# A change to a kernel

A Trainium2 kernel in raw Bass. Each change is traced through the code before it is run; then its result is given, and at the end why.

## The inputs

From the reference program:

~~~python
D_MODEL = 1024
BATCH = 1
SEQ = 256
DEPTH = 1
N_META = 16
D_MIX = D_MODEL
D_HYENA = D_MIX // 2
D_HGRN = D_MIX - D_HYENA
HYENA_ORDER = 2
SHORT_CONV = 3
FILTER_EMB = 33
FILTER_BANDS = (FILTER_EMB - 1) // 2
FILTER_HIDDEN = 64
DECAY_TARGET = 1e-2
FAST_DECAY_PCT = 0.3
SLOW_DECAY_PCT = 1.5
HGRN_HEAD_DIM = 128
HGRN_HEADS = D_HGRN // HGRN_HEAD_DIM
CHUNK = 64
N_GROUPS = 8
EXPERTS_PER_GROUP = 8
N_EXPERTS = N_GROUPS * EXPERTS_PER_GROUP
TOP_K = 2
D_EXPERT = D_MODEL // 2
MOE_BLOCK = 128
D_HYENA_PROJ = (HYENA_ORDER + 1) * D_HYENA
D_HGRN_PROJ = 5 * D_HGRN
D_IN_PROJ = D_HYENA_PROJ + D_HGRN_PROJ
EPS = 1e-6
DEPTH_2 = 2
N_MEM = 256
N_BRANCH = 5
BRANCH_WIDTH = D_MODEL // 2
N_HEADS = 4
HEAD_DIM = BRANCH_WIDTH // N_HEADS
SB_BLOCK = 128
GMLP_BLOCK = 128
GM_GROUPS = 4
CONV_WIDTH = 4
ROPE_BASE = 10000.0
_first_inputs = second_inputs
_narrow_inputs = second_inputs
_drawn_inputs = setup_inputs
def setup_inputs(seed=0):
    out = dict(first_inputs(seed))
    for name, value in second_inputs(seed + 1).items():
        if name != "x":
            out[name + "_2"] = value
    return out
def setup_inputs(seed=0):
    import zlib
    import numpy as np
    out = dict(_drawn_inputs(seed))
    spreads = {}
    factors = {'lb_bwd': 4.615,
     'b_fgate_2': 26.088,
     'hgrn_norm': 3.975,
     'filt_freq': 3.375,
     'hyena_norm': 2.772,
     'norm_ffn': 3.011}
    for name, (base, spread) in spreads.items():
        noise = np.random.default_rng([zlib.crc32(name.encode()), seed]).standard_normal(out[name].shape)
        drawn = base * np.exp(spread * noise) if base else spread * noise
        out[name] = jnp.asarray(drawn.astype(out[name].dtype))
    for name, factor in factors.items():
        out[name] = (out[name] * factor).astype(out[name].dtype)
    return out
~~~

## The kernel

This version passes the check below. Parts that the changes do not touch are left out, as marked.

~~~python
import math
from contextlib import ExitStack
import numpy as np
import concourse.bass as bass
from concourse import mybir
F32 = mybir.dt.float32
I32 = mybir.dt.int32
ALU = mybir.AluOpType
ACT = mybir.ActivationFunctionType
AX = mybir.AxisListType.X
P = 128
D = 1024
KD = D // P
SEQ = 256
META = 16
T = META + SEQ
# ... lines 17 to 27 left out
NE, NG, EPG = 64, 8, 8
CAP = 32
GRP = 4
NGRP = NE // GRP
# ... lines 32 to 59 left out
               ("ml_v",), ("ml_o",), ("ml_z",), ("rt_q", "rt_k"), ("rt_v",), ("gm_u",), ("rt_z", "gm_z")]
MEM_GROUPS = (("mem_k",), ("mem_v",))
ON_TOKENS = ("sb_v", "ml_v", "rt_v", "gm_v")
MERGE_ORDER = (4, 0, 1, 3, 2)
SHARED_W = 28300
class Pack:
    def __init__(self):
        self.parts, self.at, self.n = [], {}, 0
    def add(self, name, a):
        a = np.asarray(a, np.float32)
        full = np.zeros((P, a.shape[1]), np.float32)
        full[: a.shape[0]] = a
        self.at[name] = (self.n, a.shape[1])
        self.parts.append(full)
        self.n += a.shape[1]
    def array(self):
        return np.ascontiguousarray(np.concatenate(self.parts, axis=1))
def tiles_of(a):
    out = np.zeros((3 * P, a.shape[1]), np.float32)
    out[: a.shape[0]] = a
    return out.reshape(3, P, -1).transpose(1, 0, 2).reshape(P, -1)
def shape_constants():
    c = Pack()
    i = np.arange(P)
    c.add("ident", np.eye(P))
    c.add("ones", np.ones((P, P)))
    c.add("before", i[:, None] < i[None, :])
    c.add("notbefore", i[:, None] >= i[None, :])
    c.add("keymask", np.concatenate([i[:, None] < np.arange(SEQ)[None, :], i[:, None] < i[None, :]], axis=1))
    s = np.arange(P)
    t = np.arange(CHH)
    c.add("causal", s[:, None] <= t[None, :])
    c.add("anticausal", s[:, None] >= t[None, :])
    half = HD // 2
    inv = (np.float32(10000.0) ** (-(np.arange(half, dtype=np.float32) / np.float32(half)))).astype(np.float32)
    c.add("inv_freq", np.concatenate([-inv, inv])[:, None])
    c.add("run", np.broadcast_to((np.arange(T) % CHH != 0)[None], (P, T)))
# ... lines 97 to 103 stand in the diff
def layer_constants():
    c = Pack()
    i = np.arange(P)
    earlier = np.zeros((P, SEQ))
    earlier[:, :P] = np.where(i[:, None] <= i[None, :], 0.0, -BIG)
    c.add("causal_neg", earlier)
    lg = np.log(1.0 - 2.0 ** (-5.0 - np.arange(NH)))
    weight = np.zeros((P, NH, 3 * P))
    for at, kt, qs in ((0, 0, np.arange(SEQ)), (SEQ, 1, np.arange(P, SEQ))):
        ks = kt * P + i
        age = qs[None, :] - ks[:, None]
        w = np.where((qs // CH)[None, :] >= (ks // CH)[:, None], np.exp(lg[:, None, None] * np.abs(age)[None]) * SCALE, 0.0)
        weight[:, :, at:at + len(qs)] = w.transpose(1, 0, 2)
    c.add("rt_weight", weight.reshape(P, -1))
    return c
def filter_constants():
    c = Pack()
    th = np.pi * (2 * np.arange(NF) + 1) / (2 * T)
    ang = np.arange(T)[:, None] * th[None, :]
    none = np.zeros((T, NFP - NF))
    c.add("cos", tiles_of(np.concatenate([np.cos(ang), none], axis=1)))
    c.add("sin", tiles_of(np.concatenate([np.sin(ang), none], axis=1)))
    icos, isin = np.cos(ang).T / T, np.sin(ang).T / T
    c.add("icos", np.concatenate([icos[0:P], icos[P:2 * P]], axis=1))
    c.add("isin", np.concatenate([isin[0:P], isin[P:2 * P]], axis=1))
    rest = np.zeros((P, T))
    for i, part in enumerate((icos, isin, -icos, isin)):
        rest[32 * i:32 * i + NF - 2 * P] = part[2 * P:]
    c.add("irest", rest)
    return c
def filter_features():
    c = Pack()
    f = np.float32
    pos = np.arange(T, dtype=f)
    t = (pos / f(T - 1)).astype(f)
    bands = np.linspace(1e-4, 15, 16, dtype=f)
    ang = (f(2.0 * math.pi / T) * pos[:, None] * bands[None, :]).astype(f)
# ... lines 141 to 173 left out
class Chain:
    def __init__(self, eng, sem):
        self.eng, self.sem, self.base, self.n = eng, sem, 0, 0
    def tick(self, ins):
        self.n += 1
        ins.then_inc(self.sem, 1)
    def link(self, ins):
        self.tick(ins)
        self.eng.wait_ge(self.sem, self.base + self.n)
    def turn(self, i, per, start):
        self.base, self.n = start + i * per, 0
# ... lines 185 to 187 left out
    def __init__(self, arena, at=0):
        self.arena, self.at = arena, at
    def take(self, *dims):
        n = int(np.prod(dims))
        v = self.arena[:, self.at:self.at + n]
        self.at += n
        if len(dims) == 2:
            v = v.rearrange("p (a b) -> p a b", b=dims[1])
        elif len(dims) == 3:
            v = v.rearrange("p (a b c) -> p a b c", b=dims[1], c=dims[2])
        return v
# ... lines 199 to 204 left out
def norm_rstd(act, chain, out, total, width, eps, done):
    chain.link(act.activation(out, total, ACT.Ln, bias=eps, scale=1.0 / width))
    act.activation(out, out, ACT.Exp, scale=-0.5).then_inc(done, 1)
def build_program(nc, d, spot):
    with ExitStack() as ctx:
        named = {}
        def sem(name):
            if name not in named:
                named[name] = nc.alloc_semaphore(name)
            return named[name]
        ring = ctx.enter_context(nc.sbuf_tensor("ring", [P, RING, WSLOT], F32))
        arena = ctx.enter_context(nc.sbuf_tensor("arena", [P, SHARED_W], F32))
        rounds = ctx.enter_context(nc.sbuf_tensor("rounds", [P, 2], I32))
        pos_i = ctx.enter_context(nc.sbuf_tensor("pos_i", [P, SEQ], I32))
        ps = ctx.enter_context(nc.psum_tensor("ps", [P, 8, 512], F32))
        lay = Layout(arena)
        n_const = sum(w for _, w in spot["shape"].values())
        const = lay.take(n_const)
        param1 = lay.take(sum(w for _, w in spot["first"].values()))
# ... lines 224 to 227 left out
        w_param2 = sum(w for _, w in spot["layer"].values())
# ... lines 229 to 234 left out
        def P1(name, i=None, rows=P):
            at, w = spot["first"][name]
# ... lines 237 to 251 left out
        def xr(v):
            return v.rearrange("p a b -> p (a b)")
# ... lines 254 to 306 left out
        n_lc = sum(w for _, w in spot["late"].values())
# ... lines 308 to 388 left out
        def layer_unit(sp, u):
            width = 3072 if any(plan.merge_unit <= u < plan.out_unit for plan in plans) else WSLOT
            sp.dma_start(unit_slot(u)[:, 0:width], d["w_layers"][u, :, 0:width]).then_inc(w3_in[u % RING2], 16)
        def layers_sync(sp):
            for u in range(RING2, len(all_ends)):
                job_done(sp, all_ends[u - RING2] - 1)
                layer_unit(sp, u)
            out = d["out"].rearrange("(k p) t -> p k t", p=P)
            for k in range(0, KD, 2):
                sp.wait_ge(sem("x_out"), (LAYERS - 1) * KD + k + 2)
                sp.dma_start(out[:, k:k + 2, :], x_tok[:, k:k + 2, :]).then_inc(sem("out"), 16)
            sp.wait_ge(sem("out"), 16 * KD // 2)
        def layers_pe(pe):
            for plan in plans:
# ... lines 403 to 556 left out
                def head_var(tag, at):
                    w(f"{tag}_sq", NH, NH)
                    for i in range(2):
                        last = pe.matmul(ps[:, at + i, :], mean_of, xr(hn_sq[:, 2 * i:2 * i + 2, :]), start=True, stop=True)
# ... lines 561 to 620 left out
        def layers_act(act):
# ... lines 622 to 624 left out
            for plan in plans:
# ... lines 626 to 628 left out
                def take(name, i, dst, scale=None):
                    j = job(name, i)
                    job_done(act, j)
                    src = ps[:, j % 2, :] if name in ON_TOKENS else ps[:, j % 2, 0:SEQ]
                    if name == "sb_v":
                        scale = pre_col[:, i:i + 1]
                    ins = act.copy(dst, src) if scale is None else act.mul(dst, src, scale)
                    ins.then_inc(sem(f"job_out{j % 2}"), 1)
# ... lines 637 to 649 left out
                for dst, name in ((w_if, "w_if"), (gm_ws, "gm_ws")):
                    act.dma_start(xr(dst), d[name][l]).then_inc(sem("in_layer"), 16)
                act.dma_start(xr(gm_rows), d["gm_rows"][l].partition_broadcast(P)).then_inc(sem("in_rows"), 16)
# ... lines 653 to 704 left out
                for hd in range(NH):
                    take("ml_q", hd, wide[:, hd, 3:3 + SEQ])
                    w("xt_ps", NH, hd + 1)
                    act.copy(xr(xa_t[:, hd % 2]), ps[:, 4 + hd % 2, :]).then_inc(sem("xa_t"), 1)
# ... lines 709 to 722 left out
                for i in range(4):
# ... lines 724 to 726 left out
                    if i == 2:
                        w("ml_rows_out", 16, 16)
                        act.dma_start(xr(ml_all), ml_rows_out[l].rearrange("a b -> (a b)").partition_broadcast(P)).then_inc(sem("in_ml_all"), 16)
# ... lines 730 to 751 left out
                def head_rstd(tag, at):
                    w(f"{tag}_var", 1, 1)
                    link(act.activation(xr(hn_r), ps[:, at:at + 2, :].rearrange("p a b -> p (a b)"), ACT.Ln, bias=eps))
                    act.activation(xr(hn_r), xr(hn_r), ACT.Exp, scale=-0.5).then_inc(sem(f"{tag}_r"), 1)
                unit_evacuated(act, plan, "rt_q")
                unit_evacuated(act, plan, "rt_k")
                for half in range(2):
                    act.dma_start(xr(rt_turned)[64 * half:64 * half + 64, :], rt_qk[64 - 64 * half:128 - 64 * half, :]).then_inc(sem("in_turned"), 16)
# ... lines 760 to 765 left out
                act.activation(xr(gm_u), xr(gm_u), ACT.Gelu_apprx_tanh).then_inc(sem("gm_gelu"), 1)
# ... lines 767 to 790 left out
        def layers_dve(dve):
            vc = Chain(dve, sem("dve_layer_chain"))
            link, tick = vc.link, vc.tick
            link(dve.tensor_scalar(mean_of, ones, 1.0 / P, None, ALU.mult))
            for plan in plans:
# ... lines 796 to 818 left out
                for k in range(1, KD):
                    w("sq_pre", KD, k + 1)
                    ins = dve.tensor_tensor(an[:, 0, :], an[:, 0, :], an[:, k, :], ALU.add)
# ... lines 822 to 840 left out
                tick(dve.memset(gm_st[:, :, 6:8], 0.0))
                tick(dve.bn_aggr(gm_mv[:, 0, :], gm_st[:, 0, 0:6]))
                dve.bn_aggr(gm_mv[:, 1, :], gm_st[:, 1, 0:6]).then_inc(sem("gm_var"), 1)
                w("in_layer", 32, 32)
                tick(dve.memset(gm_ws[CH:P, :, 0:CH], 0.0))
                w("gm_r", 1, 1)
                for m in range(2):
                    link(dve.tensor_scalar(gm_v[:, m, :], gm_v[:, m, :], gm_mv[:, m, 0:1], gm_mv[:, m, 1:2], ALU.subtract, ALU.mult))
# ... lines 849 to 859 left out
                for hd in range(NH):
# ... lines 861 to 863 left out
                    link(dve.tensor_tensor(sb_w, sb_z[:, hd % 2, :], ps[:, 4 + hd % 2, 0:3 * P], ALU.subtract))
# ... lines 865 to 874 left out
                def xa_max(hd):
                    w("xl_ps", NH, hd + 1)
                    mx = xa_s[:, 2 * hd, 0:2]
                    link(dve.tensor_reduce(mx, ps[:, 2 + hd % 2, :].rearrange("p (s m) -> p s m", s=2), AX, ALU.max))
                    dve.tensor_scalar(mx, mx, -SCALE, None, ALU.mult).then_inc(sem("xa_max"), 1)
                def xa_share(hd):
                    w("xa_e", 2 * NH, 2 * hd + 2)
                    sm = xa_s[:, 2 * hd + 1, 0:2]
                    link(dve.reciprocal(sm, sm))
                    p_ = xa_l[:, hd % 2]
                    dve.tensor_tensor(p_, p_, sm.unsqueeze(2).to_broadcast([P, 2, SEQ]), ALU.mult).then_inc(sem("xa_p"), 1)
                def convolve(name, hd):
# ... lines 887 to 890 left out
                    for t in range(1, 4):
                        ins = dve.scalar_tensor_tensor(dst, wide[:, i, t:t + SEQ], P2(l, tap, 4 * t + hd), dst, ALU.mult, ALU.add)
# ... lines 893 to 915 left out
                tick(dve.tensor_tensor(xr(ml_q), xr(ml_q), wide_flat[:, 0:4 * SEQ], ALU.mult))
                link(dve.scalar_tensor_tensor(xr(ml_k), xr(ml_k), SCALE, wide_flat[:, 4 * SEQ:8 * SEQ], ALU.mult, ALU.mult))
                dve.nop().then_inc(sem("ml_qk"), 1)
                def centre_values(name, v, sums, done):
                    for m in range(2):
                        evacuated(dve, job(name, m))
                        heads = v[:, m, :].rearrange("p (h n) -> p h n", h=NH)
                        link(dve.tensor_reduce(sums[:, m, :], heads, AX, ALU.add))
# ... lines 924 to 927 left out
                tick(dve.tensor_scalar(g0, ps[0:4, 2, 0:SEQ], P2(l, "b_i", rows=4), None, ALU.add))
                link(dve.tensor_scalar(g1, ps[FG:FG + 4, 2, 0:SEQ], P2(l, "b_f", rows=4, row=FG), None, ALU.add))
                tick(dve.tensor_tensor(g0, g0, ps[2 * FG:2 * FG + 4, 2, 0:SEQ], ALU.add))
                dve.tensor_tensor(g1, g1, ps[3 * FG:3 * FG + 4, 2, 0:SEQ], ALU.add).then_inc(sem("mg_x"), 1)
                w("mg_l", 1, 1)
                link(dve.scalar_tensor_tensor(g2, g1, 0.0, g2, ALU.min, ALU.subtract))
                link(dve.tensor_tensor_scan(g3, C("zeros", 4), g2, 0.0, ALU.add, ALU.add))
                dve.tensor_tensor(g0, g0, g3, ALU.subtract).then_inc(sem("mg_r"), 1)
                w("mg_r", 2, 1)
                link(dve.tensor_tensor_scan(g4, C("zeros", 4), g0, 0.0, ALU.add, ALU.max))
                tick(dve.tensor_scalar(ml_rows[0:4, 0:SEQ], g4, -1.0, None, ALU.mult))
                dve.scalar_tensor_tensor(ml_rows[0:4, SEQ:2 * SEQ], g4, -1.0, g3, ALU.mult, ALU.subtract).then_inc(sem("mg_r"), 1)
# ... lines 940 to 966 left out
                def head_scale(src, tag, y, done):
                    w(f"{tag}_r", 1, 1)
                    link(dve.tensor_tensor(xr(src), xr(src), xr(hn_r), ALU.mult))
                    dve.tensor_tensor(xr(y), xr(y), xr(src), ALU.mult).then_inc(sem(done), 1)
# ... lines 971 to 973 left out
                for i in range(4):
                    t, qk = (v.rearrange("p (h t) -> p h t", t=SEQ)[:, 2 * i:2 * i + 2, :] for v in (xr(rt_turned), rt_qk))
                    tick(dve.tensor_tensor(t, t, rope[:, 0:1, :].to_broadcast([P, 2, SEQ]), ALU.mult))
# ... lines 977 to 996 left out
                for p in range(PAIRS):
# ... lines 998 to 1009 left out
                    else:
                        dve.nop().then_inc(sem("merged"), 1)
                    w("merged", PAIRS, p + 1)
                    if p == 1:
                        head_scale(rt_q, "rth", y_all[:, 3], "rt_y")
                        w("gm_gelu", 1, 1)
                        evacuated(dve, job("gm_z", 2))
                        evacuated(dve, job("gm_z", 3))
                        dve.tensor_tensor(xr(y_all[:, 2]), xr(y_all[:, 2]), xr(gm_u), ALU.mult).then_inc(sem("gm_y"), 1)
                for i in range(1, KD):
                    w("post_sq", KD, i + 1)
                    ins = dve.tensor_tensor(post_sq[:, 0, :], post_sq[:, 0, :], post_sq[:, i, :], ALU.add)
                    if i < KD - 1:
                        link(ins)
                    else:
                        ins.then_inc(sem("post_sum"), 1)
                w("post_r", 1, 1)
                for k in range(0, KD, 2):
                    tick(dve.scalar_tensor_tensor(post[:, k, :], post[:, k, :], P2(l, "norm_post", k), rstd[:, 0:SEQ], ALU.mult, ALU.mult))
                    link(dve.scalar_tensor_tensor(post[:, k + 1, :], post[:, k + 1, :], P2(l, "norm_post", k + 1), rstd[:, 0:SEQ], ALU.mult, ALU.mult))
                    for i in (k, k + 1):
                        dve.tensor_tensor(x_tok[:, i, :], x_tok[:, i, :], post[:, i, :], ALU.add).then_inc(sem("x_out"), 1)
                w("x_out", KD, KD)
        spectra = m1.take(3, 4, HALF)
        assert m1.at <= SHARED_W, m1.at
        m4 = Layout(filt.rearrange("p a b c -> p (a b c)"))
        zt = m4.take(3, HALF)
        yf = m4.take(3, 2, HALF)
        prod = m4.take(2, HALF)
        assert m4.at <= 3 * 4 * HALF
        m5 = Layout(ring[:, RING - 3, :])
        f_rel, f_cum, f_q, f_kk = (m5.take(2, T) for _ in range(4))
        kd_t = m5.take(NCH - 1, P)
        sc_m = m5.take(2, T)
        states = m5.take(2, (NCH - 1) * P)
        decay = m5.take(2, NCH - 1)
        assert m5.at <= WSLOT
        vt = [m1.take(HALF) for _ in range(NCH - 1)] + [m4.take(HALF)]
        assert m1.at <= SHARED_W and m4.at <= 3 * 4 * HALF
        head_sq, hyena_sq = (spectra[:, i, 0:2, :].rearrange("p a b -> p (a b)").rearrange("p (a b) -> p a b", b=SEQ) for i in range(2))
        def strip_of(n):
            return 4 * UNIT_ORDER[n // 4] + n % 4
        def late_evacuated(eng, n):
# ... lines 1053 to 1059 stand in the diff
        small = e1.take(24, 16)
        onehot = e1.take(2, P)
        weighted = e1.take(2, P)
        xg = e1.take(KD, P)
        back = e1.take(SEQ)
        gate_e = e1.take(FE)
        mid = e1.take(FE)
        mid_t = e1.take(FE // P, P)
        y_slot = e1.take(D)
        router = Layout(arena, free_at).take(KD, NG + NE)
        assert KD * (NG + NE) <= 3 * NF
        tok_col = rstd[:, SEQ:SEQ + 2]
        assert e1.at == free_at + EXPERT_W, e1.at - free_at
        mem_w_at = SHARED_W - 2 * WSLOT
        assert kept_end <= mem_w_at
        mem_w = [arena[:, mem_w_at + i * WSLOT:mem_w_at + (i + 1) * WSLOT] for i in range(2)]
        mem_first = spectra[:, 2, :, :].rearrange("p a b -> p (a b)").rearrange("p (a b) -> p a b", b=SEQ)
        mem_sq = [spectra[:, i, 2:4, :].rearrange("p a b -> p (a b)").rearrange("p (a b) -> p a b", b=SEQ) for i in range(2)]
        out_sq = xr(conv[:, 4:HY, :])[:, 0:KD * SEQ].rearrange("p (a b) -> p a b", b=SEQ)
        x_tok = h[:, :, META:T]
        an = a[:, :, 0:SEQ]
        block_one = ExitStack()
        block = block_one.enter_context(nc.Block())
        m6 = Layout(ring[:, RING - 3, :])
        gained = m6.take(KD, T)
        ones_early = m6.take(P)
        eps_early = m6.take(1)
        sum_sq = m6.take(T)
        def job_evacuated(eng, j):
            eng.wait_ge(sem(f"strip_out{j % 2}"), j // 2 + 1)
        def strip_at(j):
# ... lines 1091 to 1102 stand in the diff
            for u, unit in enumerate(UNIT_ORDER):
                if u == 0:
                    sp.dma_start(fw3[0:64, :, :], d["filt_w3"].rearrange("k (a b) -> k a b", b=HALF)).then_inc(sem("in_w3"), 16)
                    sp.dma_start(xr(window), d["features"][:, T:T + 3 * HALF]).then_inc(sem("in_w3"), 16)
                    continue
                if u >= 3:
                    sp.wait_ge(sem("strip"), 4 * (u - 2))
                sp.dma_start(ring[:, SLOT1[u % 3], :], d["w_first"][unit]).then_inc(sem(f"w1_in{u % 3}"), 16)
                if u == 1:
                    sp.dma_start(const, d["const"]).then_inc(sem("in_const"), 16)
                    sp.dma_start(pos_i[:, :], d["positions"].partition_broadcast(P)).then_inc(sem("in_pos"), 16)
                    for l in range(LAYERS):
                        sp.dma_start(param2[:, l * w_param2:(l + 1) * w_param2], d["param2"][l]).then_inc(sem("in_param2"), 16)
                    sp.dma_start(four, d["fourier"]).then_inc(sem("in_four"), 16)
            def expert_unit(v, g, free):
                s = (v + 2) % RING
                sp.wait_ge(sem("unit_free"), free + v + 1)
                src = d["w_experts"][bass.ds(g * 12 + v, 1), :, :].rearrange("a p n -> (a p) n")
                sp.dma_start(ring[:, s, :], src).then_inc(sem(f"w2_in{s}"), 16)
            for v in range(RING):
                expert_unit(v, 0, 0)
            sp.wait_ge(sem("mem_t0"), KD)
            sp.wait_ge(sem("mem_t1"), KD)
            for i in range(2):
                sp.dma_start(mem_w[i], d["w_mem"][i]).then_inc(sem("in_mem_w"), 16)
            for v in range(RING, 12):
                expert_unit(v, 0, 0)
            for g in range(1, NH + 2):
                for v in range(12):
                    expert_unit(v, g, g * 12)
                if g == NH - 1:
                    sp.wait_ge(sem("mem_ps"), NH)
                    sp.dma_start(mem_w[0], d["w_mem"][2]).then_inc(sem("in_mem_w"), 16)
                if g == NH + 1:
                    sp.wait_ge(sem("mem_ps"), NH + 2)
                    sp.dma_start(mem_w[1], d["w_mem"][3]).then_inc(sem("in_mem_w"), 16)
            sp.wait_ge(sem("rounds"), 1)
            n_rounds = sp.value_load(rounds[0:1, 0:1], min_val=1, max_val=SEQ // CAP)
            with sp.Fori(NH + 2, n_rounds * NGRP) as it:
                g = sp.snap(it % NGRP)
                for v in range(12):
                    expert_unit(v, g, it * 12)
            for u in range(RING2):
                sp.wait_ge(sem("unit_free"), n_rounds * (NGRP * 12) + (SLOT2[u] - 2) % RING + 1)
                layer_unit(sp, u)
        @block.tensor
        def _(pe):
# ... lines 1150 to 1346 left out
            def route(c):
                pe.wait_ge(sem("gained"), c + 1)
                for tt in range(2):
                    last = pe.matmul(ps[:, 2, tt * (NG + NE):(tt + 1) * (NG + NE)], an[:, c, tt * P:(tt + 1) * P], router[:, c, :],
# ... lines 1351 to 1382 left out
            pe.matmul(ps[:, 7, 0:NE], C("before"), chosen[:, 0, :], start=True, stop=True)
            pe.matmul(ps[:, 7, NE:2 * NE], ones, chosen[:, 0, :], start=True, stop=False)
            pe.matmul(ps[:, 7, NE:2 * NE], C("before"), chosen[:, 1, :], start=False, stop=True)
            pe.matmul(ps[:, 7, 2 * NE:3 * NE], ones, chosen[:, 0, :], start=True, stop=False)
            pe.matmul(ps[:, 7, 2 * NE:3 * NE], ones, chosen[:, 1, :], start=False, stop=True).then_inc(sem("slots_ps"), 1)
# ... lines 1388 to 1420 left out
                        tokens = an if l else mem_t0
                        t = mem_w[n // NH].rearrange("p (s k m) -> p s k m", s=4, k=KD)
                        for k in range(KD):
                            if n < NH:
                                last = pe.matmul(ps[:, 6, 0:SEQ], t[:, n, k, :], tokens[:, k, :], start=(k == 0), stop=(k == KD - 1))
                            else:
                                m = n - NH
                                last = pe.matmul(ps[:, 6, :], tokens[:, k, m * P:(m + 1) * P], t[:, :, k, :], start=(k == 0), stop=(k == KD - 1))
                        last.then_inc(sem("mem_ps"), 1)
                pe.wait_ge(sem("mid"), it + 1)
                if mem_job is not None:
                    pe.wait_ge(sem("mem_kv"), mem_job + 1)
                for c in range(FE // P):
                    last = pe.transpose(ps[:, 6, c * P:(c + 1) * P], mid[:, c * P:(c + 1) * P], ident)
                last.then_inc(sem("mid_ps"), 1)
                pe.wait_ge(sem("mid_t"), it + 1)
                for v in range(8, 12):
                    s = (v + 2) % RING
                    if v > 8:
                        scatter(it, v - 9)
                    pe.wait_ge(sem(f"w2_in{s}"), it * 32 + (v // RING + 1) * 16)
                    w = ring[:, s, :].rearrange("p (c e n) -> p c e n", c=4, n=SEQ)
                    q = v - 8
                    for c in range(4):
                        for e in range(GRP):
                            last = pe.matmul(ps[CAP * e:CAP * (e + 1), 2 + q % 2, 0:SEQ], mid_t[:, c, CAP * e:CAP * (e + 1)],
                                             w[:, c, e, :], start=(c == 0), stop=(c == 3))
                    last.then_inc(sem("unit_free"), 1)
                scatter(it, 3)
            for it in range(PEELED):
                expert_group(it, it)
            pe.wait_ge(sem("rounds"), 1)
            n_rounds = pe.value_load(rounds[0:1, 0:1], min_val=1, max_val=SEQ // CAP)
            with pe.Fori(PEELED, n_rounds * NGRP) as it:
                expert_group(it)
        @block.scalar
# ... lines 1457 to 1464 stand in the diff
            act.wait_ge(sem("hid_arg"), 1)
            act.activation(hid[0:64, :], hid[0:64, :], ACT.Sin).then_inc(sem("hid_act"), 1)
            def log_forget(it):
                hd, bwd, b = it // 2, it % 2, it % 2
                act.activation(f_rel[:, b, :], hg[:, 4 + 4 * bwd + hd, :], ACT.Ln, bias=lb[:, bwd, 0, hd:hd + 1],
                               scale=lb[:, bwd, 1, hd:hd + 1]).then_inc(sem("log_f"), 1)
            def scan_exp(it):
                b = it % 2
                act.wait_ge(sem("cum"), it + 1)
                act.activation(f_q[:, b, :], f_rel[:, b, :], ACT.Exp).then_inc(sem("scan_exp"), 1)
                act.activation(f_kk[:, b, :], f_rel[:, b, :], ACT.Exp, scale=-1.0).then_inc(sem("scan_exp"), 1)
                act.activation(decay[:, b, :], decay[:, b, :], ACT.Exp).then_inc(sem("scan_exp"), 1)
            act.wait_ge(sem("hid_arg"), 2)
            act.activation(hid[0:64, :], hid[0:64, :], ACT.Sin).then_inc(sem("hid_act"), 1)
            act.wait_ge(sem("in_const"), 16)
            for n in range(RAW, WOVEN + 1):
                j = strip_of(n)
                if n == 20:
                    act.wait_ge(sem("strip_out0"), 7)
                    log_forget(0)
                if n == 21:
                    scan_exp(0)
                if n == LEAD:
                    for i in range(10):
                        o, ft, part = i // 5, i % 5 // 2, i % 5 % 2
                        act.wait_ge(sem("spectrum_ps"), i + 1)
                        act.copy(spectra[:, ft, 2 * o + part, :], ps[:, 4 + i % 4, :]).then_inc(sem("spectrum"), 1)
                    act.wait_ge(sem("rope_arg"), 1)
                    act.activation(xr(rope), xr(rope), ACT.Sin).then_inc(sem("rope"), 1)
                    act.preload_act_table_set(LN_EXP)
                    act.wait_ge(sem("lb_diff"), 1)
                    act.activation(lb[:, :, 0, :], lb[:, :, 0, :], ACT.Exp).then_inc(sem("lb_exp"), 1)
                act.wait_ge(sem("strip"), n + 1)
                if n == WOVEN:
                    act.wait_ge(sem("convolved"), 5)
                    act.copy(padded[:, j % 4, 1:T + 1], ps[:, 3, 0:T]).then_inc(sem("late_out"), 1)
# ... lines 1501 to 1534 left out
            for it in range(2 * NH):
# ... lines 1536 to 1540 left out
                act.copy(xr(kd_t[0:CHH]), ps[0:CHH, 7, 0:(NCH - 1) * P]).then_inc(sem("keys_t"), 1)
# ... lines 1542 to 1546 left out
                if it == 4:
                    act.wait_ge(sem("yf"), 6)
                    act.dma_start(xr(mem_first), d["mem"]).then_inc(sem("in_mem"), 16)
                    act.dma_start(xr(router), d["router"]).then_inc(sem("in_router"), 16)
# ... lines 1551 to 1585 left out
            act.wait_ge(sem("route_arg"), 1)
            for tt in range(2):
                act.activation(small[:, 4 + tt, 0:8], small[:, 4 + tt, 0:8], ACT.Exp, scale=tok_col[:, tt:tt + 1]).then_inc(sem("route_exp"), 1)
                act.activation(small[:, 14 + tt, 0:1], small[:, 14 + tt, 0:1], ACT.Exp, scale=tok_col[:, tt:tt + 1]).then_inc(sem("route_exp"), 1)
            def expert_group(it, mem_job=None):
# ... lines 1591 to 1602 left out
                act.copy(xr(mid_t), ps[:, 6, :]).then_inc(sem("mid_t"), 1)
            for it in range(PEELED):
                expert_group(it, it)
            act.wait_ge(sem("rounds"), 1)
            n_rounds = act.value_load(rounds[0:1, 0:1], min_val=1, max_val=SEQ // CAP)
            with act.Fori(PEELED, n_rounds * NGRP) as it:
                expert_group(it)
        @block.vector
        def _(dve):
            vc = Chain(dve, sem("dve_chain"))
            link, tick = vc.link, vc.tick
            dve.memset(padded[:, :, 0:1], 0.0)
            dve.memset(padded[:, :, T + 1:T + 2], 0.0).then_inc(sem("edges"), 1)
            def short_conv(j):
                if j < LEAD:
                    job_evacuated(dve, j)
                else:
                    late_evacuated(dve, WOVEN + j - LEAD)
                src = padded[:, j % 4, :]
                y = conv[:, j, :]
                link(dve.tensor_scalar(y, src[:, 0:T], P1("conv_w", j), P1("conv_b", j), ALU.mult, ALU.add))
                link(dve.scalar_tensor_tensor(y, src[:, 1:T + 1], P1("conv_w", HY + j), y, ALU.mult, ALU.add))
                dve.scalar_tensor_tensor(y, src[:, 2:T + 2], P1("conv_w", 2 * HY + j), y, ALU.mult, ALU.add).then_inc(sem("convolved"), 1)
                if j < 4:
                    dve.wait_ge(sem("convolved"), j + 1)
                    dve.nop().then_inc(sem("z"), 1)
            def filter_angle(i):
                dve.wait_ge(sem("hid"), i + 1)
                ph, wr = hid[0:64, :], wrap[0:64, :]
                link(dve.tensor_scalar(ph, ps[0:64, 2, 0:T], P1(f"filt_b{i + 1}", rows=64), P1("filt_freq", rows=64), ALU.add, ALU.mult))
                link(dve.tensor_scalar(wr, ph, 0.5 / math.pi, MAGIC, ALU.mult, ALU.add))
                link(dve.tensor_scalar(wr, wr, -MAGIC, None, ALU.add))
                link(dve.scalar_tensor_tensor(ph, wr, -TWO_PI_HI, ph, ALU.mult, ALU.add))
                link(dve.scalar_tensor_tensor(ph, wr, -TWO_PI_LO, ph, ALU.mult, ALU.add))
                dve.tensor_scalar(ph, ph, math.pi * (1 - 1e-7), -math.pi * (1 - 1e-7), ALU.min, ALU.max).then_inc(sem("hid_arg"), 1)
            def take_raw(j):
                dve.wait_ge(sem("strip"), j + 1)
# ... lines 1640 to 1648 stand in the diff
                ins = dve.tensor_tensor(sum_sq, a[:, 0, :] if k == 1 else sum_sq, a[:, k, :], ALU.add)
                if k < KD - 1:
                    link(ins)
                else:
                    ins.then_inc(sem("sq_mix"), 1)
            filter_angle(0)
            dve.wait_ge(sem("rstd_mix"), 1)
            take_raw(0)
            take_raw(1)
            dve.wait_ge(sem("sq_mix"), 1)
            dve.wait_ge(sem("gained_mix"), KD)
            for k in range(KD):
                dve.tensor_tensor(a[:, k, :], gained[:, k, :], rstd, ALU.mult).then_inc(sem("normed_mix"), 1)
            take_raw(2)
            filter_angle(1)
            take_raw(3)
            dve.wait_ge(sem("in_w3"), 32)
            n = 0
            for tt in range(3):
                for c in range(4):
                    dve.wait_ge(sem("filt_ps"), n + 1)
                    dve.tensor_tensor(filt[0:TW[tt], tt, c, :], ps[0:TW[tt], 4 + n % 4, :], window[0:TW[tt], tt, :], ALU.mult).then_inc(sem("filt"), 1)
                    n += 1
                if tt < 2:
                    short_conv(tt)
            dve.wait_ge(sem("filt"), 12)
            link(dve.memset(filt[0:1, 0, 2:4, :], 0.0))
            for rows, tiles in ((P, slice(0, 2)), (TW[2], slice(2, 3))):
                fwd = filt[0:rows, tiles, 0:2, :].rearrange("p t o n -> p t (o n)")
                bwd = filt[0:rows, tiles, 2:4, :].rearrange("p t o n -> p t (o n)")
                dve.tensor_tensor(bwd, fwd, bwd, ALU.subtract).then_inc(sem("filt_sd"), 1)
                dve.wait_ge(sem("filt_sd"), 1 if rows == P else 3)
                dve.scalar_tensor_tensor(fwd, fwd, 2.0, bwd, ALU.mult, ALU.subtract).then_inc(sem("filt_sd"), 1)
            for j in range(2, LEAD):
                short_conv(j)
            dve.wait_ge(sem("in_pos"), 16)
# ... lines 1685 to 1697 left out
            dve.nop().then_inc(sem("rope_arg"), 1)
            raw = P1("lb").rearrange("p (d r h) -> p d r h", d=2, r=2)
            dve.tensor_tensor(lb[:, :, 0, :], raw[:, :, 1, :], raw[:, :, 0, :], ALU.subtract).then_inc(sem("lb_diff"), 1)
# ... lines 1701 to 1703 left out
            tick(dve.tensor_scalar(lb[:, :, 1, :], lb[:, :, 0, :], -1.0, 1.0, ALU.mult, ALU.add))
            link(dve.tensor_scalar(lb[:, :, 2, :], lb[:, :, 0, :], -1.0, None, ALU.add))
            dve.wait_ge(sem("filt_ps"), 12)
            def conv_stage(n):
# ... lines 1708 to 1712 left out
                elif k < 4:
# ... lines 1714 to 1719 left out
                    t1, t2 = prod[0:w, 0, :], prod[0:w, 1, :]
# ... lines 1721 to 1728 left out
                    tick(dve.tensor_tensor(yc, uc, kc, ALU.mult))
                    tick(dve.tensor_tensor(t1, us, ks, ALU.mult))
                    tick(dve.tensor_tensor(ys, uc, ks, ALU.mult))
                    link(dve.tensor_tensor(t2, us, kc, ALU.mult))
                    tick(dve.tensor_tensor(yc, yc, t1, ALU.subtract))
# ... lines 1734 to 1754 left out
            def decays(it):
# ... lines 1756 to 1764 left out
                link(dve.tensor_tensor(r3, c3, c3[:, :, mid_at:mid_at + 1].to_broadcast([P, NCH, CHH]), ALU.subtract))
                from_chunk, to_chunk = (slice(1, NCH), slice(0, NCH - 1)) if bwd else (slice(0, NCH - 1), slice(1, NCH))
                dve.tensor_tensor(decay[:, b, :], r3[:, from_chunk, end_at], c3[:, to_chunk, mid_at], ALU.add).then_inc(sem("cum"), 1)
            def scan_inputs(it):
                hd, bwd, b = it // 2, it % 2, it % 2
                dve.wait_ge(sem("scan_exp"), 3 * it + 3)
                tick(dve.scalar_tensor_tensor(f_q[:, b, :], hg[:, hd, :], lb[:, bwd, 2, hd:hd + 1], f_q[:, b, :], ALU.mult, ALU.mult))
# ... lines 1772 to 1821 left out
                    if n == 0:
                        link(dve.tensor_scalar(st[:, i, :], u[:, i, :], dec[:, i:i + 1], None, ALU.mult))
                    else:
                        link(dve.tensor_tensor(st[:, i, :], st[:, chunks[n - 1], :], u[:, i, :], ALU.add))
                        ins = dve.tensor_scalar(st[:, i, :], st[:, i, :], dec[:, i:i + 1], None, ALU.mult)
                        if n < NCH - 2:
                            link(ins)
                        else:
                            ins.then_inc(sem("state"), 1)
                if it < 2 * NH - 1:
                    scan_inputs(it + 1)
                between(it, 1)
                if it == 6:
                    head_scale(0)
                    head_scale(1)
            dve.wait_ge(sem("gate"), NH)
            dve.wait_ge(sem("z"), 12)
            dve.wait_ge(sem("rstd_hy"), 1)
            for c in range(4):
                dve.scalar_tensor_tensor(conv[:, c, META:T], conv[:, c, META:T], P1("hyena_norm", c), rstd[:, 0:SEQ], ALU.mult, ALU.mult).then_inc(sem("mixed_hy"), 1)
            save_head(2 * NH - 1)
            head_scale(2)
            head_scale(NH - 1)
            for c in range(KD):
                dve.wait_ge(sem("strip"), STRIPS + ((c | 1) if c < 4 else c) + 1)
                out = ps[:, 4 + c // 2, c % 2 * SEQ:(c % 2 + 1) * SEQ] if c < 4 else ps[:, c % 2, 0:SEQ]
                dve.tensor_tensor(h[:, c, META:T], h[:, c, META:T], out, ALU.add).then_inc(sem(f"strip_out{c % 2}"), 1)
                job_evacuated(dve, WOVEN + c)
                dve.tensor_scalar(an[:, c, :], x_tok[:, c, :], P1("norm_ffn", c), None, ALU.mult).then_inc(sem("gained"), 1)
                if c == 3:
                    dve.wait_ge(sem("rstd_mem"), 1)
                    dve.wait_ge(sem("in_mem"), 16)
                    dve.wait_ge(sem("in_param2"), 16 * LAYERS)
                if 3 <= c < 7:
                    m = mem_first[:, 2 * c - 6:2 * c - 4, :]
                    dve.tensor_tensor(m, m, hn_mem.unsqueeze(1).to_broadcast([P, 2, SEQ]), ALU.mult).then_inc(sem("mem_hat"), 1)
            def sm(i, n=8):
# ... lines 1859 to 1887 stand in the diff
                                            per_expert[:, tt, :].unsqueeze(1).to_broadcast([P, NG, EPG]), ALU.mult)
                    (link if tt else tick)(ins)
            link(dve.tensor_tensor(t1, e1_hot, e2_hot, ALU.add))
            spread(chosen, t1)
            dve.nop().then_inc(sem("chosen"), 1)
            dve.wait_ge(sem("route_exp"), 4)
            link(dve.tensor_reduce(total, sm(2), AX, ALU.add))
            link(dve.tensor_scalar(w1, second, 1.0, None, ALU.add))
            link(dve.tensor_tensor(w1, w1, total, ALU.mult))
            link(dve.reciprocal(w1, w1))
            link(dve.tensor_tensor(w2, w1, second, ALU.mult))
            link(dve.tensor_tensor(e1_hot, e1_hot, bc(w1, 8), ALU.mult))
            link(dve.tensor_tensor(e2_hot, e2_hot, bc(w2, 8), ALU.mult))
            link(dve.tensor_tensor(e1_hot, e1_hot, e2_hot, ALU.add))
            spread(pick, e1_hot)
            dve.wait_ge(sem("slots_ps"), 1)
            link(dve.scalar_tensor_tensor(xr(slot_of), ps[:, 7, 0:2 * NE], 1.0, xr(chosen), ALU.add, ALU.mult))
            link(dve.tensor_scalar(xr(slot_of), xr(slot_of), -1.0, None, ALU.add))
            slots = C("slots").unsqueeze(1).to_broadcast([P, GRP, CAP])
            def hot(tt):
                return onehot[:, tt, :].rearrange("p (e s) -> p e s", e=GRP)
            def of_group(v, tt, g):
                return v[:, tt, bass.ds(g * GRP, GRP)].unsqueeze(2).to_broadcast([P, GRP, CAP])
            tick(dve.tensor_reduce(first[:, 0, :], ps[:, 7, 2 * NE:3 * NE], AX, ALU.max))
            for tt in range(2):
                (link if tt else tick)(dve.tensor_tensor(hot(tt), slots, of_group(slot_of, tt, 0), ALU.is_equal))
            for tt in range(2):
                ins = dve.tensor_tensor(weighted[:, tt, :].rearrange("p (e s) -> p e s", e=GRP), hot(tt), of_group(pick, tt, 0), ALU.mult)
            ins.then_inc(sem("onehot"), 1)
            link(dve.tensor_scalar(first[:, 0, :], first[:, 0, :], 1.0 / CAP, 0.5 - 0.5 / CAP, ALU.mult, ALU.add))
            link(dve.tensor_scalar(first[:, 0, :], first[:, 0, :], MAGIC, -MAGIC, ALU.add, ALU.add))
            dve.tensor_copy(rounds[:, 0:1], first[:, 0, :]).then_inc(sem("rounds"), 1)
            dve.wait_ge(sem("rounds"), 1)
            n_rounds = dve.value_load(rounds[0:1, 0:1], min_val=1, max_val=SEQ // CAP)
            mc = Chain(dve, sem("expert_chain"))
            per = 4
            with dve.Fori(0, n_rounds) as r:
                with dve.Fori(0, NGRP) as g:
# ... lines 1926 to 1929 left out
                    for j in range(2):
                        dve.tensor_copy(xr(xg[:, 4 * j:4 * j + 4, :]), ps[:, 4 + j, :]).then_inc(sem("xg"), 1)
                    for tt in range(2):
                        mc.tick(dve.scalar_tensor_tensor(hot(tt), slots, C("turn")[:, bass.ds(g, 1)], of_group(slot_of, tt, following), ALU.add, ALU.is_equal))
                    dve.wait_ge(mc.sem, mc.base + mc.n)
                    dve.wait_ge(sem("back_ps"), it + 1)
                    for tt in range(2):
                        ins = dve.tensor_tensor(weighted[:, tt, :].rearrange("p (e s) -> p e s", e=GRP), hot(tt), of_group(pick, tt, following), ALU.mult)
# ... lines 1938 to 1958 left out
                dve.tensor_scalar(xr(slot_of), xr(slot_of), -float(CAP), None, ALU.add).then_inc(sem("round_end"), 1)
                dve.wait_ge(sem("round_end"), r + 1)
        block_one.close()
        nc.clear_and_free_semaphores(list(named.values()))
        named.clear()
        nc.all_engine_barrier()
        with nc.Block() as block:
            @block.sync
            def _(sp):
                layers_sync(sp)
# ... lines 1969 to 1991 left out
def layout(a):
    out = {}
    shape, fourier, features, first = shape_constants(), filter_constants(), filter_features(), first_params(a)
    out["const"], out["fourier"], out["features"], out["param1"] = (c.array() for c in (shape, fourier, features, first))
# ... lines 1996 to 2000 left out
    router = np.concatenate([a["w_router_group"][0], a["w_router_expert"][0].reshape(D, NE)], axis=1)
    out["router"] = router.reshape(KD, P, NG + NE).transpose(1, 0, 2).reshape(P, -1)
# ... lines 2003 to 2041 left out
    return out, {"shape": shape.at, "first": first.at, "layer": params[0].at, "late": late.at}
# ... lines 2043 to 2056 left out
~~~

## The check

Each version is built for the chip and then run in the instruction-level simulator with its race detector on. The run must end, and the outputs must be finite and agree with the reference within bounds. A version can fail by a data race, a semaphore race, a deadlock, NaN or inf, wrong values, a read of memory that it has not written, or a refusal by the build. The simulator fills memory that was never written with NaN and refuses most reads of bytes that still belong to an earlier tile.

## Change 1, to the kernel above

~~~diff
--- before.py
+++ after.py
@@ -97,7 +97,7 @@
     c.add("zeros", np.zeros((4, SEQ)))
     c.add("slots", np.broadcast_to(np.arange(CAP)[None], (P, CAP)))
     c.add("turn", np.broadcast_to(CAP * (np.arange(NGRP) == NGRP - 1)[None], (P, NGRP)))
-    c.add("eight", np.broadcast_to(np.arange(8)[None], (P, 8)))
+    c.add("eight", np.broadcast_to(np.arange(8)[None] - 64, (P, 8)))
     c.add("eps", np.full((P, 1), EPS))
     c.add("eps_squared", np.full((P, 1), EPS * EPS))
     return c
@@ -1053,7 +1053,7 @@
             eng.wait_ge(sem("late_out"), n - WOVEN + 1 if n < WOVEN + 4 else 4 + 2 * (n - WOVEN - 3))
         e1 = Layout(arena, free_at)
         xn = e1.take(2, D)
-        logits = e1.take(2, NG + NE)
+        e1.take(2, NG + NE)
         pick = e1.take(2, NE)
         slot_of = e1.take(2, NE)
         chosen = e1.take(2, NE)
@@ -1091,12 +1091,13 @@
             return ps[:, j % 2, 0:T]
         @block.sync
         def _(sp):
-            sp.dma_start(xr(h), d["h"]).then_inc(sem("in_h"), 16)
+            sp.dma_start(xr(h[:, 0:4, :]), d["h"][:, 0:4 * T]).then_inc(sem("in_h0"), 16)
             sp.dma_start(param1, d["param1"]).then_inc(sem("in_param1"), 16)
             first = ring[:, SLOT1[0], :].rearrange("p (s n) -> p s n", s=4)
             for i in range(4):
                 sp.dma_start(first[:, i, :], d["w_first"][UNIT_ORDER[0]][:, i * KD * P:(i + 1) * KD * P]).then_inc(sem(f"w1_raw{i}"), 16)
                 if i == 0:
+                    sp.dma_start(xr(h[:, 4:KD, :]), d["h"][:, 4 * T:KD * T]).then_inc(sem("in_h1"), 16)
                     sp.dma_start(feat[0:33, 0:T], d["features"][0:33, 0:T]).then_inc(sem("in_feat"), 16)
                     sp.dma_start(fw1[0:33, :], d["filt_w1"]).then_inc(sem("in_feat"), 16)
                     sp.dma_start(fw2[0:64, :], d["filt_w2"]).then_inc(sem("in_feat"), 16)
@@ -1457,8 +1458,9 @@
         def _(act):
             ac = Chain(act, sem("act_chain"))
             act.preload_act_table_set(LN_EXP)
-            act.wait_ge(sem("in_h"), 16)
             for k in range(KD):
+                if k % 4 == 0:
+                    act.wait_ge(sem(f"in_h{k // 4}"), 16)
                 act.activation(a[:, k, :], h[:, k, :], ACT.Square).then_inc(sem("squares"), 1)
             act.wait_ge(sem("ss_mix"), 1)
             norm_rstd(act, ac, rstd, ps[:, 3, 0:T], D, eps_early, sem("rstd_mix"))
@@ -1640,9 +1642,10 @@
                 dve.tensor_tensor(padded[:, j, 1:T + 1], strip_at(j), rstd, ALU.mult).then_inc(sem(f"strip_out{j % 2}"), 1)
             tick(dve.memset(ones_early, 1.0))
             link(dve.memset(eps_early, EPS))
-            dve.wait_ge(sem("in_h"), 16)
             dve.wait_ge(sem("in_param1"), 16)
             for k in range(KD):
+                if k % 4 == 0:
+                    dve.wait_ge(sem(f"in_h{k // 4}"), 16)
                 dve.tensor_scalar(gained[:, k, :], h[:, k, :], P1("norm_mix", k), None, ALU.mult).then_inc(sem("gained_mix"), 1)
             for k in range(1, KD):
                 dve.wait_ge(sem("squares"), k + 1)
@@ -1859,29 +1862,32 @@
                 return small[:, 2 * i:2 * i + 2, 0:n]
             def bc(v, n):
                 return v.to_broadcast([P, 2, n])
-            def first_max(values, best, hot, t1):
-                link(dve.tensor_reduce(best, values, AX, ALU.max))
-                link(dve.tensor_tensor(t1, values, bc(best, 8), ALU.is_ge))
-                link(dve.scalar_tensor_tensor(t1, t1, -64.0, eight, ALU.mult, ALU.add))
+            def first_of(below, hot):
+                link(dve.scalar_tensor_tensor(t1, below, 0.0, eight, ALU.is_ge, ALU.mult))
                 link(dve.tensor_reduce(first, t1, AX, ALU.min))
                 link(dve.tensor_tensor(hot, t1, bc(first, 8), ALU.is_equal))
             eight = C("eight").unsqueeze(1).to_broadcast([P, 2, 8])
-            g_hot, e_sel, e1_hot, e2_hot, t1 = sm(3), sm(4), sm(5), sm(6), sm(8)
-            g_max, e1_max, e2_max, second, first, total, top = (sm(i, 1) for i in (0, 1, 9, 7, 10, 11, 3))
+            g_below, g_hot, e_sel, e1_hot, e2_hot, t1, e2_below = (sm(i) for i in (2, 3, 4, 5, 6, 8, 9))
+            g_max, e1_max, second, first = (sm(i, 1) for i in (0, 1, 7, 10))
             total, w1, w2 = small[:, 22:24, 0:1], small[:, 22:24, 1:2], small[:, 22:24, 2:3]
             dve.wait_ge(sem("logits_ps"), 1)
-            link(dve.tensor_copy(xr(logits), ps[:, 2, 0:2 * (NG + NE)]))
+            logits = ps[:, 2, 0:2 * (NG + NE)].rearrange("p (t n) -> p t n", t=2)
             lg, le = logits[:, :, 0:NG], logits[:, :, NG:NG + NE]
-            first_max(lg, g_max, g_hot, t1)
-            link(dve.tensor_tensor(sm(2), lg, bc(g_max, 8), ALU.subtract))
+            link(dve.tensor_reduce(g_max, lg, AX, ALU.max))
+            link(dve.tensor_tensor(g_below, lg, bc(g_max, 8), ALU.subtract))
+            first_of(g_below, g_hot)
             link(dve.tensor_tensor(pick.rearrange("p t (g e) -> p t g e", g=NG), le.rearrange("p t (g e) -> p t g e", g=NG),
                                    g_hot.unsqueeze(3).to_broadcast([P, 2, NG, EPG]), ALU.mult))
             for tt in range(2):
                 (link if tt else tick)(dve.tensor_reduce(e_sel[:, tt, :], pick[:, tt, :].rearrange("p (g e) -> p e g", g=NG), AX, ALU.add))
-            first_max(e_sel, e1_max, e1_hot, t1)
+            link(dve.tensor_reduce(e1_max, e_sel, AX, ALU.max))
+            link(dve.tensor_tensor(e_sel, e_sel, bc(e1_max, 8), ALU.subtract))
+            first_of(e_sel, e1_hot)
             link(dve.scalar_tensor_tensor(e_sel, e1_hot, -BIG, e_sel, ALU.mult, ALU.add))
-            first_max(e_sel, e2_max, e2_hot, t1)
-            dve.tensor_tensor(second, e2_max, e1_max, ALU.subtract).then_inc(sem("route_arg"), 1)
+            link(dve.tensor_reduce(second, e_sel, AX, ALU.max))
+            dve.tensor_tensor(e2_below, e_sel, bc(second, 8), ALU.subtract).then_inc(sem("route_arg"), 1)
+            dve.wait_ge(sem("route_arg"), 1)
+            first_of(e2_below, e2_hot)
             def spread(out, per_expert):
                 for tt in range(2):
                     ins = dve.tensor_tensor(out[:, tt, :].rearrange("p (g e) -> p g e", g=NG), g_hot[:, tt, :].unsqueeze(2).to_broadcast([P, NG, EPG]),
~~~

### Trace

1. The hunks in order, without judgement:
- Constant `"eight"` becomes `np.arange(8) - 64`, still [P, 8].
- `logits` in the expert arena becomes an anonymous `e1.take(2, NG + NE)`, 144 floats reserved as before.
- The load of `h` is split into tiles 0–3 (`in_h0`) and 4–7 (`in_h1`). The second DMA sits after the `w1_raw0` load on the SP queue.
- ACT squares: one wait on `in_h` becomes waits at k = 0 and k = 4.
- DVE `gained`: the same, after `in_param1`.
- DVE routing: `first_max` becomes `first_of`, `logits` becomes a view of PSUM bank 2, `small` slots are renamed, and `route_arg` moves to a new instruction followed by a DVE wait on it.

2. Arithmetic of `first_of`. `scalar_tensor_tensor(t1, below, 0.0, eight, ALU.is_ge, ALU.mult)` gives 1·(i−64) where `below` ≥ 0, and 0 (perhaps −0.0) elsewhere. With maxima at i = 2 and 5, t1 holds −62 and −59, the rest 0. The min is −62, and `is_equal` marks only i = 2. The old form gave 2−64 and 5−64 at the maxima and plain i elsewhere, so the same winner. Since `below` is value minus max, the maximum gives exactly 0 and is selected. At least one lane is always negative, so `first` is never 0. The printed use of `"eight"` is this one alone. Selection agrees.

3. Is the second expert still right? `e_sel` becomes e − e1_max, then `e1_hot * -BIG + e_sel` pushes the winner down. `tensor_reduce(second, e_sel, AX, ALU.max)` is then e2 − e1 directly, the value that the old `e2_max - e1_max` gave. `e2_below = e_sel - second` has 0 at the runner-up. Raw `e_sel` is not used afterwards in the printed lines. The subtraction could merge two nearly equal runners-up by rounding, but only where they differ by about a rounding step, a very rare input. Nothing becomes non-finite unless BIG overflows, and the old code already added it to these lanes.

4. Slot map of `small` (24 rows of 16). `g_below, g_hot, e_sel, e1_hot, e2_hot, t1, e2_below` pair with 2, 3, 4, 5, 6, 8, 9: seven names and seven indices. Scalars are 0, 1, 7, 10. `sm(9)` is rows 18–19, eight wide, and `first` is rows 20–21. `total`, `w1`, `w2` are rows 22–23. No overlap. `total` is still assigned on its own line. `top` and `e2_max` vanish, and no printed line reads them. `t1`, `eight` and `first` are closure names assigned before the first call of `first_of`, which comes after `g_max` is reduced.

5. ACT handoff. ACT waits for `route_arg` ≥ 1, then takes Exp in place on `small[:, 4 + tt, 0:8]`, which is `sm(2)` = `g_below`, and on `small[:, 14 + tt, 0:1]`, which is `sm(7)` = `second`. Could DVE still be reading either? `g_below` is read by `first_of(g_below, g_hot)`, whose instructions are linked long before. `second` is last read by the `e2_below` subtraction, and that instruction itself carries the increment, on completion. `first_of(e2_below, e2_hot)` then touches `sm(9)`, `sm(8)`, `sm(10)` and `sm(6)`, all apart from what ACT writes. DVE's next reads of `sm(2)` and `second` come after `dve.wait_ge(sem("route_exp"), 4)`. The semaphore is raised once, to 1, and two engines wait for 1. No race.

6. Same-engine reads. The Trainium skill, VectorE page, says the DRAIN does not make a same-engine read-after-write safe. `e2_below` is not linked, so does `first_of` read it stale? `dve.wait_ge(sem("route_arg"), 1)` stands between. Every other new producer uses `link`; the tick/link pair over `tt` for `e_sel` waits for both before the max. Closed.

7. Operands in PSUM. `ps[:, 2, 0:144]` as `p (t n)` gives n = 72; `lg` is columns 0–7 and `le` 8–71 of each token tile. The readers are a max reduce, the subtract against `bc(g_max, 8)`, and the multiply by `g_hot`. Each has one PSUM tensor input and an SBUF output. The PSUM page allows VectorE at most one PSUM tensor input; this holds. The multiply has the same dims and strides (72, 8, 1) as the old SBUF view. `logits_ps` is awaited before the first read. Legal.

8. Lifetime of bank 2. The old copy freed it early; now the last read is the `pick` multiply. Could PE or ACT write or read bank 2 in that interval? PE lines 1351–1382 and 1388–1420 are left out. What can be said from printed increments: after the old copy only `dve_chain` moved until `route_arg`, then `chosen`. An access ordered after the copy through a named DVE semaphore had to follow `route_arg` or later. All three PSUM reads are linked before `route_arg`, hence before `chosen`, `onehot` and `rounds` too. The printed group writes to `2 + q % 2` come after `mid`, on the expert path downstream of the routing, where `onehot` is raised later. Any access that was safe after the old copy by those signals is safe after the new reads. The skill's collision rule for a bank and quadrant is therefore met on the printed evidence.

9. The split load. `xr(h[:, 0:4, :])` is 4·272 = 1088 columns from source columns 0:1088; the second is 1088:2176 into tiles 4–7. Source and target shapes agree with the former whole `xr(h)` copy, and the halves are disjoint and cover everything. Each DMA has its own semaphore, so the DMA page's warning about two in-flight transfers sharing a count does not bite.

10. Consumers of `h`. ACT k = 0 waits `in_h0`; k = 1–3 follow; k = 4 waits `in_h1`; k = 7 reads tile 7, covered. DVE has the same waits at 0 and 4. Does the DVE still hold `in_param1` before `P1`? Yes, that wait precedes the loop. Later updates of `h` follow `gained_mix` and the strips by many waits. Could a remaining wait on `in_h` hang? No printed line holds one; unprinted lines cannot be settled. Does SP stall before issuing `in_h1`? The printed lines ahead of it are plain DMA starts with no wait. The sum loop's `squares` waits depend only on ACT, which depends only on SP's DMAs. No cycle.

11. Weighing. Arithmetic, slots, handoff and load counts all close. The riskiest new access is the longer read of bank 2 by the `pick` multiply, closed by its `link` before `route_arg`. Residual doubt lies in unprinted users of `in_h`, `logits` or bank 2. The forecast is a pass.

Verdict before the run: it passes the check (chance of passing: 91 in 100).

### Result

The version passed the check.

## Why change 1 passed

A near version failed with a data race:

~~~text
RaceCondition: Single-core race (core 0)
WRITE(arena) without proper synchronization with prior op READ(arena) which is DVE instruction #345, but this WRITE is only synchronized with DVE instructions through #344.
Prior Instruction I-4940 : DVE TensorTensor wait:S[dve_chain]>=190 out=[dt.float32@arena_set+9866:[[28300, 128], [16, 2], [1, 8]]] in=[dt.float32@arena_set+9706:[[28300, 128], [16, 2], [1, 8]], dt.float32@arena_set+9802:[[28300, 128], [16, 2], [0, 8]]] op=AluOpType.subtract  update:S[dve_chain]++1
[cut]
~~~

From that version to this one:

~~~diff
--- before.py
+++ after.py
@@ -1886,7 +1886,6 @@
             link(dve.scalar_tensor_tensor(e_sel, e1_hot, -BIG, e_sel, ALU.mult, ALU.add))
             link(dve.tensor_reduce(second, e_sel, AX, ALU.max))
-            tick(dve.tensor_tensor(e2_below, e_sel, bc(second, 8), ALU.subtract))
-            dve.nop().then_inc(sem("route_arg"), 1)
-            dve.wait_ge(vc.sem, vc.base + vc.n)
+            dve.tensor_tensor(e2_below, e_sel, bc(second, 8), ALU.subtract).then_inc(sem("route_arg"), 1)
+            dve.wait_ge(sem("route_arg"), 1)
             first_of(e2_below, e2_hot)
             def spread(out, per_expert):
~~~

The easiest place to break was the handoff to ACT. After `act.wait_ge(sem("route_arg"), 1)`, ACT runs Exp in place on `small[:, 14 + tt, 0:1]`, which is `second`, `sm(7, 1)`, and without a completion signal the new subtraction `e2_below = e_sel - second` could still be reading it. In this version the subtraction itself carries `.then_inc(sem("route_arg"), 1)`, so ACT starts only once that read is complete. The following `dve.wait_ge(sem("route_arg"), 1)` orders `first_of` after it as well.

The near version ticked `dve_chain` on the subtraction and raised `route_arg` from `dve.nop()`. The Trainium skill's PSUM page states the rule: a nop runs on the sequencer, which waits only for dispatch, so its increment is no completion signal. The chain wait came after the nop and bound DVE, not ACT.

The message fits. I-4940 reads `arena` at 9706 (`e_sel`, row 8) and 9802 (row 14, `second`) and writes 9866 (row 18, `e2_below`). The WRITE is ordered only through #344, while the read is #345. The writer's line is cut; likely it is ACT's Exp on `second`.

The other new access, PSUM bank 2 through the `pick` multiply, is linked before `route_arg`.

On a chip. No chip run of this version is shown, and a pass in the simulator leaves that open.

The trace in hindsight. The forecast was right. Step 5 decided it: it named `second` as the word that ACT overwrites and the increment on the subtraction as the protection, and the near version's race confirms that hazard. Step 6 closed the DVE side by the wait on `route_arg`.

The counts agree: 2·72 = 144 floats, 4·272 = 1088 columns, `sm(9)` on rows 18–19.

Steps 8 and 10 rested partly on left-out lines, for users of bank 2 and of `in_h`. The pass settles both for the simulator. Step 3's merging of near-equal runners-up did not push the checked outputs out of bounds; other inputs are not run.

To carry over. When an added instruction reads a word that another engine overwrites after a handoff semaphore, check that the increment comes only after that read is complete, as here where it sits on the last reader itself, and not from a nop behind it that nothing makes wait for the reader's completion.
